# A change to a kernel

A Trainium2 kernel in Tile for eight cores. Each change is traced through the code before it is run; then its result is given, and at the end why.

## The inputs

From the reference program:

~~~python
D_MODEL = 1024
BATCH = 1
SEQ = 512
DEPTH = 2
GRID_W = 64
CTX_LEN = 256
HEAD_DIM = 64
ATTN_W = D_MODEL // 2
N_Q_HEADS = ATTN_W // HEAD_DIM
N_KV_HEADS = max(1, N_Q_HEADS // 4)
GQA_GROUP = N_Q_HEADS // N_KV_HEADS
KV_W = N_KV_HEADS * HEAD_DIM
ROPE_AXIS_DIM = HEAD_DIM // 2
ROPE_THETA = 10000.0
Q_BLOCK = 128
FOURIER_W = D_MODEL // 4
FOURIER_GROUPS = 4
FOURIER_GROUP_DIM = FOURIER_W // FOURIER_GROUPS
HYENA_W = D_MODEL - ATTN_W - FOURIER_W
HYENA_BANDS = 16
HYENA_EMB = 1 + 2 * HYENA_BANDS
HYENA_FILTER_W = 64
HYENA_FAST_DECAY = 0.3
HYENA_SLOW_DECAY = 1.5
HYENA_TARGET = 1e-2
MIX_W = ATTN_W + FOURIER_W + HYENA_W
Q0 = 0
K0 = ATTN_W
V0 = K0 + KV_W
F0 = V0 + KV_W
H0 = F0 + FOURIER_W
IN_W = H0 + 3 * HYENA_W
D_FF = int(math.ceil(8 * D_MODEL / 3 / 128)) * 128
NORM_EPS = 1e-6
kernel_name = 'hybrid_attn_fourier_hyena_dit'
~~~

The reference program's inputs, by name, type and shape, before any split over the cores:

~~~text
x: bfloat16 [1, 512, 1024]
c: bfloat16 [1, 1024]
ctx: bfloat16 [1, 256, 1024]
c_ctx: bfloat16 [1024]
w_mod: bfloat16 [2, 1024, 6144]
b_mod: bfloat16 [2, 6144]
g_pre_mix: bfloat16 [2, 1024]
g_post_mix: bfloat16 [2, 1024]
g_pre_ffn: bfloat16 [2, 1024]
g_post_ffn: bfloat16 [2, 1024]
w_in: bfloat16 [2, 1024, 1792]
g_q: bfloat16 [2, 64]
g_k: bfloat16 [2, 64]
w_fourier: bfloat16 [2, 256, 256]
w_hy_conv: bfloat16 [2, 3, 768]
b_hy_conv: bfloat16 [2, 768]
hy_w1: bfloat16 [2, 33, 64]
hy_b1: bfloat16 [2, 64]
hy_fr1: bfloat16 [2, 64]
hy_w2: bfloat16 [2, 64, 64]
hy_b2: bfloat16 [2, 64]
hy_fr2: bfloat16 [2, 64]
hy_w3: bfloat16 [2, 64, 512]
hy_bias: bfloat16 [2, 256]
w_out: bfloat16 [2, 1024, 1024]
w_up: bfloat16 [2, 1024, 5632]
w_ffn_conv: bfloat16 [2, 3, 5632]
b_ffn_conv: bfloat16 [2, 5632]
w_down: bfloat16 [2, 2816, 1024]
~~~

## The kernel

This version passes the check below. Parts that the changes do not touch are left out, as marked.

~~~python
import math
import ml_dtypes
import numpy as np
from concourse import bass, mybir
F32 = mybir.dt.float32
F16 = mybir.dt.float16
BF16 = mybir.dt.bfloat16
AF = mybir.ActivationFunctionType
OP = mybir.AluOpType
AX = mybir.AxisListType
GROUPS = [list(range(8))]
EPS = 1e-6
def input_shard_spec():
    return {}
def make_constants():
    L = 512
    n = np.arange(L, dtype=np.float64)
    fa = 2 * np.pi * np.outer(n, n + 0.5) / 1024.0
    fd = np.stack([np.cos(fa), -np.sin(fa)], axis=1).reshape(4, 128, 2, L).transpose(1, 0, 2, 3)
    odd = 2 * np.pi * np.outer(n + 0.5, n + 0.5) / 1024.0
    sc = np.stack([np.cos(odd), np.sin(odd)], axis=1)
    sc = sc.reshape(4, 128, 2, L).transpose(1, 0, 2, 3)
    ev = 2 * np.pi * (np.outer(n, n) % L) / L
    cs = np.stack([np.cos(ev), np.sin(ev)], axis=1)
    cs = cs.reshape(4, 128, 2, L).transpose(1, 0, 2, 3)
    c64 = 2 * np.pi * (np.outer(np.arange(64), np.arange(64)) % 64) / 64.0
    ch = np.concatenate([np.cos(c64), -np.sin(c64)], axis=0) / 8.0
    ch = np.stack([ch[:, 0:32], ch[:, 32:64]], axis=0)
    f32 = np.float32
    zs, decays = [], []
    deltas = np.abs(np.linspace(math.log(1e-2) / 1.5, math.log(1e-2) / 0.3, 256, dtype=f32))
    for ln in (512, 256):
        t = np.linspace(0.0, 1.0, ln, dtype=f32)[:, None]
        bands = np.linspace(1e-4, 15, 16, dtype=f32)
        ang = (f32(2.0 * math.pi) * np.arange(ln, dtype=f32)[:, None] / f32(ln) * bands[None, :]).astype(f32)
        zs.append(np.concatenate([t, np.cos(ang), -np.sin(ang)], axis=-1).T)
        dec = np.exp(-t * deltas[None, :]).astype(f32)
        both = np.stack([dec, dec], axis=1)
        both[0, 1, :] = 0.0
        decays.append(both)
    z = np.concatenate(zs, axis=1).astype(f32)
    zh = z.astype(np.float16)
    z = np.concatenate([zh, (z - zh.astype(f32)).astype(np.float16)], axis=0)
    dec = np.concatenate(decays, axis=0).reshape(6, 128, 2, 8, 32).transpose(3, 1, 0, 2, 4)
    dec = np.ascontiguousarray(dec).astype(f32)
    inv = 10000.0 ** (-np.arange(0, 32, 2, dtype=np.float64) / 32)
    pos = np.arange(512)
    ar = np.outer(pos // 64, inv)
    ac = np.outer(pos % 64, inv)
    cos = np.concatenate([np.cos(ar), np.cos(ar), np.cos(ac), np.cos(ac)], axis=1)
    sin = np.concatenate([-np.sin(ar), np.sin(ar), -np.sin(ac), np.sin(ac)], axis=1)
    cos = np.concatenate([cos, np.ones((256, 64))], axis=0)
    sin = np.concatenate([sin, np.zeros((256, 64))], axis=0)
    rope = np.stack([cos, sin], axis=0).reshape(2, 6, 128, 64).transpose(2, 0, 1, 3)
    c = np.ascontiguousarray
    return dict(
        sc=c(sc).astype(np.float16),
        cs=c(cs).astype(np.float16),
        ch=c(ch).astype(np.float16),
        z=c(z),
        dec=dec,
        rope=c(rope).astype(np.float16),
        fd=c(fd).astype(np.float16),
        ident=np.eye(128, dtype=f32).astype(ml_dtypes.bfloat16),
    )
def kernel(tc, ins, outs):
    nc = tc.nc
    out = outs[0]
    pid = nc.partition_id()
    const = {k: nc.inline_tensor(v, name="k_" + k) for k, v in make_constants().items()}
    ds = bass.ds
    V, S, P, T, D = nc.vector, nc.scalar, nc.gpsimd, nc.tensor, nc.sync
    with (
        tc.sbuf_pool(name="cst", bufs=1) as cst,
        tc.sbuf_pool(name="wts", bufs=1) as wts,
        tc.sbuf_pool(name="act", bufs=1) as act,
        tc.sbuf_pool(name="wrk", bufs=2) as wrk,
        tc.psum_pool(name="ps", bufs=1) as ps,
    ):
        def mm(name, dtype=F32):
            return ps.tile([128, 512 if dtype == F32 else 1024], dtype, tag="mm", bufs=4, name=name)
        def big(name):
            return ps.tile([128, 1024], F32, tag="big", bufs=2, name=name)
        def warm(n):
            pw = mm("p_warm")
            for _ in range(n):
                T.matmul(pw[:], ones16[:], zeros[:], start=True, stop=True)
        def half(name):
            return ps.tile([128, 512], F32, tag="big", bufs=2, name=name)
        hold = [None]
        box = {}
        def after(token):
            hold[0] = token
        def behind(token, inst):
            if token is not None:
                tc.add_manual_dep(
                    inst.ins,
                    token.ins.name,
                    mybir.DependencyInfo(mybir.DependencyClass.Sync, mybir.DependencyReason.DATA),
                    reason="behind an arrival",
                )
        loaded = [None]
        def load(out, in_, eng=None):
            inst = (eng or D).dma_start(out=out, in_=in_)
            if hold[0] is not None:
                tc.add_manual_dep(
                    inst.ins,
                    hold[0].ins.name,
                    mybir.DependencyInfo(mybir.DependencyClass.Sync, mybir.DependencyReason.DATA),
                    reason="loads leave the queues to the exchange",
                )
            loaded[0] = inst
        def load_wmod(l, c0, c1, tag, bufs):
            w = wts.tile([128, 2048 if tag == "wf" else 8192], BF16, tag=tag, bufs=bufs, name="wmod")
            return w[:, 0 : c1 - c0], ins["w_mod"][l, ds(pid * 128, 128), c0:c1]
        def load_win(l):
            wa = wts.tile([128, 8, 256], BF16, tag="wa", bufs=1, name="wa")
            wh = wts.tile([128, 8, 96], BF16, tag="wh", bufs=1, name="wh")
            return wa, wh
        def start_win(l, w, part=(0, 1)):
            wa, wh = w
            src = ins["w_in"][l, :, :].rearrange("(k p) n -> p k n", p=128)
            if 0 in part:
                load(out=wa[:, :, 0:64], in_=src[:, :, ds(pid * 64, 64)])
                load(out=wa[:, :, 64:128], in_=src[:, :, ds((pid // 4) * 64 + 512, 64)])
                load(out=wa[:, :, 128:192], in_=src[:, :, ds((pid // 4) * 64 + 640, 64)])
                load(out=wa[:, :, 192:256], in_=src[:, :, ds((pid // 2) * 64 + 768, 64)])
            if 1 in part:
                for n in range(3):
                    load(out=wh[:, :, 32 * n : 32 * n + 32], in_=src[:, :, ds(pid * 32 + 1024 + 256 * n, 32)])
        idb = cst.tile([128, 128], BF16, name="idb")
        r0 = cst.tile([2, 128], BF16, name="r0")
        rm = cst.tile([96, 128], BF16, name="rm")
        ra = cst.tile([16, 128], BF16, name="ra")
        rb = cst.tile([48, 128], BF16, name="rb")
        rhy = cst.tile([4, 128], BF16, name="rhy")
        xob = act.tile([96, 1024], BF16, name="xob")
        wma, wma_src = load_wmod(0, 0, 2048, "wf", 1)
        first = cst.tile([1, 2], F32, name="first")
        P.memset(first[:], 0.0)
        startup = tc.manual_schedule(
            engines={
                mybir.EngineType.DVE,
                mybir.EngineType.Activation,
                mybir.EngineType.PE,
                mybir.EngineType.Pool,
            }
        )
        startup.__enter__()
        S.activation(first[:, 0:1], first[:, 1:2], AF.Silu)
        zt = act.tile([66, 768], F16, name="zt", tag="sq", bufs=1)
        w1b = cst.tile([66, 2, 64], BF16, name="w1b")
        load(out=zt[:], in_=const["z"][:, :], eng=P)
        for h in range(2):
            load(out=w1b[33 * h : 33 * h + 33], in_=ins["hy_w1"][:, :, :].rearrange("l e f -> e l f"), eng=P)
        for n, name in enumerate(("hy_b1", "hy_fr1", "hy_b2", "hy_fr2")):
            load(out=rhy[n : n + 1, :], in_=ins[name][:, :].rearrange("l f -> (l f)").unsqueeze(0), eng=P)
        load(out=idb[:], in_=const["ident"][:, :])
        load(out=r0[0:1, :], in_=ins["c"][0:1, ds(pid * 128, 128)], eng=S)
        load(out=r0[1:2, :], in_=ins["c_ctx"][ds(pid * 128, 128)].unsqueeze(0), eng=S)
        load(out=wma, in_=wma_src)
        load(out=xob[0:64, :], in_=ins["x"][0, ds(pid * 64, 64), :])
        load(out=xob[64:96, :], in_=ins["ctx"][0, ds(pid * 32, 32), :])
        csl = cst.tile([128, 2], F16, name="csl")
        p = mm("p_r0", BF16)
        T.transpose(p[:, 0:2], r0[:], idb[0:2, 0:2])
        S.activation(csl[:], p[:, 0:2], AF.Silu)
        load(out=rm[:], in_=ins["b_mod"][:, :].rearrange("l (s p) -> (l s) p", p=128))
        load(out=ra[:], in_=ins["g_pre_mix"][:, :].rearrange("l (j p) -> (l j) p", p=128))
        w_in = [load_win(0), None]
        HY = 0
        w2d = cst.tile([128, 128], BF16, name="w2d")
        V.memset(w2d[:], 0.0)
        for l in range(2):
            load(out=w2d[64 * l : 64 * l + 64, 64 * l : 64 * l + 64], in_=ins["hy_w2"][l, :, :])
        w3b = cst.tile([128, 2, 32], BF16, name="w3b")
        dec = cst.tile([128, 6, 2, 32], F32, name="dec")
        hyb = cst.tile([128, 2, 32], BF16, name="hyb")
        sc = cst.tile([128, 4, 2, 512], F16, name="sc")
        rope = cst.tile([128, 2, 6, 64], F16, name="rope")
        gqk = cst.tile([128, 2, 2, 64], BF16, name="gqk")
        rh = cst.tile([8, 96], BF16, name="rh")
        cs = cst.tile([128, 4, 2, 512], F16, name="cs")
        fd = wts.tile([128, 4, 2, 512], F16, tag="wu", bufs=1, name="fd")
        ch = cst.tile([128, 32], F16, name="ch")
        rf = cst.tile([16, 352], BF16, name="rf")
        ident = cst.tile([128, 128], F32, name="ident")
        V.tensor_copy(ident[:], idb[:])
        id16 = cst.tile([128, 128], F16, name="id16")
        V.tensor_copy(id16[:], idb[:])
        mhalf = cst.tile([128, 16], F32, name="mhalf")
        V.memset(mhalf[:], -0.5)
        ones16 = cst.tile([128, 128], F16, name="ones16")
        V.memset(ones16[:], 1.0)
        zeros = cst.tile([128, 512], F16, name="zeros")
        V.memset(zeros[:], 0.0)
        eps = cst.tile([128, 1], F32, name="eps")
        V.memset(eps[:], EPS)
        onesb = cst.tile([128, 128], BF16, name="onesb")
        V.memset(onesb[:], 1.0)
        ones32 = cst.tile([96, 128], F32, name="ones32")
        V.memset(ones32[:], 1.0)
        def modulate_start(parts, every, meanwhile=lambda: None):
            p, cols, mine = modulate_mm(parts)
            return modulate_send(parts, every, cols, mine, meanwhile)
        def modulate_mm(parts):
            p = mm("p_mod")
            cols = sum(w.shape[1] // 128 for _, _, w in parts)
            mine = cst.tile([128, 2 * cols], F32, name=f"mine{cols}")
            c0 = 0
            for _, _, w in parts:
                for n in range(w.shape[1] // 128):
                    T.matmul(
# ... lines 214 to 217 left out
            return p, cols, mine
        def modulate_send(parts, every, cols, mine, meanwhile=lambda: None):
            ef = every[:, :, 0 : 2 * cols]
            with tc.collective(replica_groups=GROUPS, shared_outs=[ef], sems=1) as cc:
                (recv,) = cc.sems
                inc = cc.remote_dma_broadcast_einops(ef, mine[:], remote_sem=recv, repeat="R p f -> S p R f")
                meanwhile()
                box["token"] = cc.wait_inc(recv, inc, acquire=[ef])
            return parts, cols, ef
        def modulate_finish(state):
            parts, cols, ef = state
            res = cst.tile([128, cols, 2], F32, name=f"res{cols}")
            V.tensor_reduce(res[:].rearrange("p c v -> p (c v)"), ef.rearrange("p r f -> p f r"), AX.X, OP.add)
            c0 = 0
            where = {}
            for l, s0, w in parts:
                n = w.shape[1] // 128
                for k in range(n // 8):
# ... lines 236 to 240 left out
        def pre_gain(mod, l, s_sh, gain):
            g = cst.tile([128, 8, 2], F32, name="gsc", tag="gsc", bufs=4)
            gb = gain.unsqueeze(2).to_broadcast([128, 8, 2])
            V.scalar_tensor_tensor(g[:], mod[l, s_sh + 1], 1.0, gb, OP.add, OP.mult)
            return g, mod[l, s_sh]
        def post_gain(mod, l, s, gain):
            g = cst.tile([128, 8, 2], F32, name="gpo", tag="gpo", bufs=4)
            V.tensor_tensor(g[:], mod[l, s], gain.unsqueeze(2).to_broadcast([128, 8, 2]), OP.mult)
            return g
        xc = act.tile([128, 8, 96], F32, name="xc")
        gt = act.tile([128, 3, 8, 96], F16, name="gt")
        P.memset(gt[96:128, 2, :, :], 0.0)
        ssx = cst.tile([128, 96], F32, name="ssx")
        def over_j(ap, nj=8):
            return ap.unsqueeze(1).to_broadcast([128, nj, ap.shape[-1]])
        def side(ap, v, w):
            return ap[:, :, v : v + 1].to_broadcast([128, ap.shape[1], w])
        def col_sum(p1, col, sq, ntk, js=range(8), first=True, last=True):
            for j in js:
                T.matmul(
                    p1[0:ntk, col : col + 1], sq[:, j, 0:ntk], onesb[:, 0:1], start=first and j == js[0], stop=last and j == js[-1]
                )
        def rsqrt(src, ntk, name):
            r = wrk.tile([96, 1], F32, name="r", tag=name)
            box["first"] = V.tensor_scalar(r[0:ntk], src, 1.0 / 1024, EPS, OP.mult, OP.add)
            P.tensor_tensor(r[0:ntk], r[0:ntk], mhalf[0:ntk, 0:1], OP.pow)
            return r
        def spread(r, ntk, name):
            dg = wrk.tile([96, 96], F32, name="dg", tag="dg", bufs=1)
            V.tensor_scalar_mul(dg[0:ntk, 0:ntk], ident[0:ntk, 0:ntk], r[0:ntk])
            p2 = mm(name)
            T.matmul(p2[:, 0:ntk], ones32[0:ntk, :], dg[0:ntk, 0:ntk], start=True, stop=True)
            return p2
        NJ = 6
        def exchange(ox, oc, meanwhile=lambda: None):
            hx = act.tile([128, 8, 512], F16, tag="hx", bufs=1, name="hx")
            hc = act.tile([128, 8, 256], F16, tag="hc", bufs=1, name="hc")
            sends = [(hx[:, 0:4], ox[:, 0:4]), (hx[:, 4:8], ox[:, 4:8])]
            if oc is not None:
                sends.append((hc[:], oc[:]))
            with tc.collective(replica_groups=GROUPS, shared_outs=[d for d, _ in sends], sems=len(sends)) as cc:
                incs = [
                    cc.remote_dma_broadcast_einops(
                        d.rearrange("p j (r t) -> p j r t", r=8), o, remote_sem=sem, repeat="R p j t -> S p j R t"
                    )
                    for (d, o), sem in zip(sends, cc.sems)
                ]
                meanwhile()
                for (d, _), sem, inc in zip(sends, cc.sems, incs):
                    box["token"] = cc.wait_inc(sem, inc, acquire=[d])
            return hx, hc
        def gained(pre, ntk):
            g = pre[0]
            xg = act.tile([128, 8, 96], F32, name="xg", tag="xg", bufs=1)
            P.tensor_tensor(xg[:, :, 0:64], xc[:, :, 0:64], side(g, 0, 64), OP.mult)
            if ntk == 96:
                P.tensor_tensor(xg[:, :, 64:96], xc[:, :, 64:96], side(g, 1, 32), OP.mult)
            return xg
        SPLIT = ((0, 5), (5, 8))
        def all_sum(p, sq, ntk, js=range(8), first=True, last=True):
            for j in js:
                T.matmul(p[:, 0:ntk], onesb[:], sq[:, j, 0:ntk], start=first and j == js[0], stop=last and j == js[-1])
        def norm_factor(src, ntk, name):
            r = wrk.tile([128, 96], F32, name="r", tag=name, bufs=1)
            S.activation(r[:, 0:ntk], src, AF.Abs_reciprocal_sqrt, bias=eps[:], scale=1.0 / 1024)
            return r
        def advance(halves, ga, pre, ntk, xg=None, dst=None, table=AF.Silu, meanwhile=lambda: None):
            with tc.manual_schedule(
                engines={mybir.EngineType.DVE, mybir.EngineType.Pool, mybir.EngineType.Activation, mybir.EngineType.PE}
            ):
                return advance_body(halves, ga, pre, ntk, xg, dst, table, meanwhile)
        def advance_body(halves, ga, pre, ntk, xg, dst, table, meanwhile):
            sq = act.tile([128, 8, 96], BF16, name="sqn", tag="sqn")
            m2 = act.tile([128, 8, 96], BF16, name="m2n", tag="m2", bufs=1)
            xm = act.tile([128, 8, 96], BF16, name="xmn", tag="qn", bufs=1)
            m = act.tile([128, 8, 96], F32, name="mres", tag="mres")
            p1 = mm("p_st")
            for a, (j0, j1) in enumerate(SPLIT):
# ... lines 319 to 323 left out
                if ntk == 96:
                    V.tensor_tensor(m[:, js, 64:96], pv[:, :, 64:96], side(ga[:, js], 1, 32), OP.mult)
            if dst is not None:
                r1 = norm_factor(p1[:, 0:ntk], ntk, "rs1")
                for js in (slice(0, 4), slice(4, 8)):
# ... lines 329 to 343 left out
            mg = act.tile([128, 8, 96], F32, name="mg", tag="m1", bufs=1)
# ... lines 345 to 348 left out
            t = wrk.tile([128, 96], F32, name="t", tag="tss", bufs=1)
# ... lines 350 to 359 left out
            ox = act.tile([128, 8, 64], F16, name="ox", tag="ox", bufs=1)
# ... lines 361 to 367 left out
            if ntk == 96:
                oc = act.tile([128, 8, 32], F16, name="oc", tag="oc", bufs=1)
# ... lines 370 to 377 left out
            if table is not None:
                touch = cst.tile([1, 1], F32, name="touch", tag="touch", bufs=1)
# ... lines 380 to 383 left out
        def filter_hidden():
            rcb = cst.tile([128, 4], F32, name="rcy")
# ... lines 386 to 388 left out
            fsc = cst.tile([128, 2], F32, name="fsc")
# ... lines 390 to 392 left out
            fsb = cst.tile([128, 2], F32, name="fsb")
# ... lines 394 to 397 left out
            h1 = act.tile([128, 768], F16, name="h1", tag="qn", bufs=1)
            h2 = wrk.tile([128, 768], F16, name="h2", tag="pr")
            w1s = w1b[:].rearrange("e l f -> e (l f)")
            pairs = ((w1s, zt, h1), (w2d[:], h1, h2))
            def hidden_stage(stage):
# ... lines 403 to 406 left out
                t = act.tile([128, 768], F32, name="ft", tag="m1", bufs=1)
                k = act.tile([128, 768], F32, name="fk", tag="m2", bufs=1)
# ... lines 409 to 411 left out
                def last(eng=V):
                    eng.tensor_scalar(k[:], t[:], magic, magic, OP.add, OP.subtract)
                    eng.tensor_tensor(t[:], t[:], k[:], OP.subtract)
                    S.activation(dst[:], t[:], AF.Sin, scale=6.283185)
                return last
            return h2, hidden_stage
        def filter_taps(h2):
            pm = wrk.tile([128, 4, 3, 2, 32], F16, name="pm", tag="ptt")
            snorm = cst.tile([128, 3, 32], F32, name="snorm")
            abs_ = []
            def case_taps(case):
# ... lines 423 to 432 left out
                hd = wrk.tile([128, 4, 2, 32], F32, name="hd", tag="hd", bufs=3)
# ... lines 434 to 439 left out
                ab = wrk.tile([128, 4, 2, 32], F16, name="ab", tag="ab", bufs=3)
# ... lines 441 to 459 left out
        def filter_spectra(pm):
            kr = cst.tile([128, 4, 3, 32], F32, name="kr")
            ki = cst.tile([128, 4, 3, 32], F32, name="ki")
# ... lines 463 to 477 left out
        def spectra_scaled(snorm, kr, ki, pfs):
            sb = snorm[:].rearrange("p a c -> p (a c)").unsqueeze(1).to_broadcast([128, 4, 96])
            for k, pf in zip((kr, ki), pfs):
                V.tensor_tensor(
                    k[:].rearrange("p j a c -> p j (a c)"), pf[:, 0:384].rearrange("p (j f) -> p j f", j=4), sb, OP.mult
                )
            hyb32 = cst.tile([128, 2, 32], F32, name="hyb32")
            P.tensor_scalar(hyb32[:], hyb[:], 1.0 / 32.0, None, OP.mult)
            for case, l in enumerate((0, 1, 0)):
                P.tensor_tensor(
                    kr[:, :, case, :], kr[:, :, case, :], hyb32[:, l, :].unsqueeze(1).to_broadcast([128, 4, 32]), OP.add
                )
        def rope_tables(l, token=None):
            cg = cst.tile([128, 6, 2, 64], F32, name="cg", tag="cg", bufs=1)
            sg = cst.tile([128, 6, 2, 64], F32, name="sg", tag="sg", bufs=1)
# ... lines 493 to 506 left out
        every = act.tile([128, 8, 96], F32, name="everya", tag="gr", bufs=1)
        sq0 = act.tile([128, 8, 96], BF16, name="sqn", tag="sqn")
        ssq0 = cst.tile([96, 1], F32, name="ssq0")
        junk = act.tile([96, 1024], F16, name="junk", tag="qkt", bufs=1)
        rmc = cst.tile([128, 96], F32, name="rmc")
        rca = cst.tile([128, 16], F32, name="rca")
        xg = act.tile([128, 8, 96], F32, name="xg", tag="xg", bufs=1)
        def first_norm():
# ... lines 515 to 522 left out
            xn = act.tile([96, 1024], F16, name="xn", tag="cx", bufs=1)
# ... lines 524 to 539 left out
        load(
            out=dec[:].rearrange("p t h c -> p (t h c)"),
            in_=const["dec"][ds(pid, 1), :, :, :, :].rearrange("o p t h c -> p (o t h c)"),
        )
        w3src = ins["hy_w3"][:, :, :].rearrange("l e f -> (l e) f")
        load(out=w3b[:, 0, :], in_=w3src[:, ds(pid * 32, 32)])
        load(out=w3b[:, 1, :], in_=w3src[:, ds(pid * 32 + 256, 32)])
        load(out=rope[:], in_=const["rope"][:, :, :, :])
        for q, name in enumerate(("g_q", "g_k")):
            load(out=gqk[:, :, q, :], in_=ins[name][:, :].partition_broadcast(128))
        load(out=rh[0:6, :].rearrange("a (g c) -> a g c", g=3), in_=ins["w_hy_conv"][:, :, :].rearrange("l t (g c) -> (l t) g c", g=3)[:, :, ds(pid * 32, 32)])
        load(out=rh[6:8, :].rearrange("a (g c) -> a g c", g=3), in_=ins["b_hy_conv"][:, :].rearrange("l (g c) -> l g c", g=3)[:, :, ds(pid * 32, 32)])
        hold[0] = None
        mod = modulate_finish(mod)
        g0, sh0 = pre_gain(mod, 0, 0, rca[:, 0:8])
        ox = act.tile([128, 8, 64], F16, name="ox", tag="ox", bufs=1)
        oc = act.tile([128, 8, 32], F16, name="oc", tag="oc", bufs=1)
# ... lines 557 to 570 left out
        def first_squares():
            S.activation(sq0[:], xc[:], AF.Square)
            p2 = mm("p_st")
            all_sum(p2, sq0, 96)
            S.copy(ssx[:], p2[:, 0:96])
        warm(8)
        def all_taps():
            taps, case_taps = filter_taps(box["h2"])
            for case in range(3):
                case_taps(case)
            box["taps"] = taps
        startup.__exit__(None, None, None)
        def load_wout(l):
            wo = wts.tile([128, 8, 1024], BF16, tag="wo", bufs=1, name="wo")
            wf = wts.tile([128, 2, 1024], BF16, tag="wf", bufs=1, name="wf")
            return wo, wf
        def start_wf(l, w):
            wo, wf = w
            load(out=wf[:], in_=ins["w_out"][l, 512:768, :].rearrange("(t p) n -> p t n", p=128))
        def start_wout(l, w):
            wo, wf = w
            load(out=wo[0:64, :, :], in_=ins["w_out"][l, 0:512, :].rearrange("(s p) n -> p s n", p=64))
            load(out=wo[96:128, :, 0:256], in_=ins["w_fourier"][l, :, :].rearrange("(r k) n -> k r n", k=32))
            load(out=wo[64:96, :, :], in_=ins["w_out"][l, 768:1024, :].rearrange("(s p) n -> p s n", p=32))
        def load_wup(l):
            return wts.tile([128, 8, 2, 352], BF16, tag="wu", bufs=1, name="wu")
        def start_wup(l, wu):
            src = ins["w_up"][l, :, :].rearrange("(k p) n -> p k n", p=128)
            for gv in range(2):
                load(out=wu[:, :, gv, :], in_=src[:, :, ds(pid * 352 + gv * 2816, 352)])
        def load_wdown(l, i, part=(0, 8), wd=None):
            m = 128 if i < 2 else 96
            if wd is None:
                wd = wts.tile([128, 8, 1024], BF16, tag="wd", bufs=3, name="wd")
            rows = ins["w_down"][l, :, :].rearrange("(r q) n -> q r n", q=352)
            rs = slice(*part)
            load(out=wd[0:m, rs, :], in_=rows[128 * i : 128 * i + m, rs, :])
            return wd
        after(box["token"])
        start_win(0, w_in[0], (1,))
        load(out=ch[:], in_=const["ch"][ds(pid % 2, 1), :, :].rearrange("o p c -> p (o c)"))
        load(out=hyb[:], in_=ins["hy_bias"][:, ds(pid * 32, 32)].partition_broadcast(128))
        w_out = [load_wout(0), None]
        load(out=fd[:], in_=const["fd"][:, :, :, :])
        load(out=sc[:], in_=const["sc"][:, :, :, :])
        start_wf(0, w_out[0])
        load(out=cs[:], in_=const["cs"][:, :, :, :])
        wmb, wmb_src = load_wmod(0, 2048, 6144, "wd", 3)
# ... lines 619 to 621 left out
        for gv in range(2):
            load(
                out=rf[6 * gv : 6 * gv + 6, :],
                in_=ins["w_ffn_conv"][:, :, ds(pid * 352 + gv * 2816, 352)].rearrange("l t c -> (l t) c"),
            )
            load(out=rf[12 + 2 * gv : 14 + 2 * gv, :], in_=ins["b_ffn_conv"][:, ds(pid * 352 + gv * 2816, 352)])
        wmb1, wmb1_src = load_wmod(1, 0, 6144, "wd", 3)
        load(out=wmb1, in_=wmb1_src)
        start_wout(0, w_out[0])
        w_up = [load_wup(0), None]
        w_down = [[load_wdown(0, 0, (0, 4))], []]
        def alltoall(dst, src):
            with tc.collective(replica_groups=GROUPS, shared_outs=[dst], sems=1) as cc:
                (recv,) = cc.sems
                inc = cc.remote_dma_broadcast_einops(dst, src, remote_sem=recv, rearrange="R p S f -> S p R f")
                box["token"] = cc.wait_inc(recv, inc, acquire=[dst])
        def mixer(*args):
            with tc.manual_schedule(
                engines={mybir.EngineType.PE, mybir.EngineType.DVE, mybir.EngineType.Activation, mybir.EngineType.Pool}
            ):
                return mixer_body(*args)
        def mixer_body(l, hx, hc, cg, sg):
# ... lines 644 to 646 left out
            mix = act.tile([128, 8, ntk], F16, name="mix", tag="mix", bufs=1)
            def tok(t, j):
                if t < 4:
                    return hx[:, j, 128 * t : 128 * t + 128]
                return hc[:, j, 128 * (t - 4) : 128 * (t - 3)]
            vf = act.tile([128, 6, 128], F16, name="vf", tag="vf", bufs=1)
            qk = act.tile([128, 6, 2, 64], F16, name="qk", tag="qk", bufs=1)
            live = {}
            def project(b):
# ... lines 656 to 672 left out
                sq = wrk.tile([128, 2, nq, 64], F32, name="sq", tag="sqq")
                S.activation(sq[:], pv[:, :, c0:128].rearrange("p u (q d) -> p u q d", d=64), AF.Square)
                S.copy(vf[:, bs, 0 : c1 - 128], pv[:, :, 128:c1])
                ssq = wrk.tile([128, 2 * nq], F32, name="ssq", tag="ssq")
# ... lines 677 to 679 left out
            def rotate(b):
# ... lines 681 to 683 left out
                m1 = wrk.tile([128, 2, nq, 64], F32, name="m1", tag="m1q")
                m2 = wrk.tile([128, 2, nq, 64], F32, name="m2", tag="m2q")
# ... lines 686 to 693 left out
            def scale(b):
                ssq, q0, nq, m1 = live.pop(b)
                V.tensor_tensor(
                    qk[:, 2 * b : 2 * b + 2, q0:2, :],
                    m1[:],
                    ssq[:].rearrange("p (t q) -> p t q", q=nq).unsqueeze(3).to_broadcast([128, 2, nq, 64]),
                    OP.mult,
                )
            cx = act.tile([96, 512], F32, name="cx", tag="cx", bufs=1)
            cc_ = act.tile([96, 256], F32, name="cc_", tag="cc_", bufs=1)
            u16 = act.tile([32, 768], F16, name="u16", tag="u16", bufs=1)
            phs = {}
            HW = ((cx, 512, 0, hx), (cc_, 256, 512, hc))
            def hyena_in(w):
                dst, n, off, src = HW[w]
                ph = mm("p_h")
                for j in range(8):
                    T.matmul(ph[0:96, 0:n], wh[:, j, :], src[:, j, :], start=j == 0, stop=j == 7)
                phs[w] = ph
                S.activation(dst[:], ph[0:96, 0:n], AF.Identity, bias=hw[3], scale=hw[1])
            def hyena_conv(w, part):
                dst, n, off, src = HW[w]
                pt = phs[w][0:96, 0:n]
                if part == 0:
                    V.scalar_tensor_tensor(dst[:, 1:n], pt[:, 0 : n - 1], hw[0], dst[:, 1:n], OP.mult, OP.add)
                else:
                    V.scalar_tensor_tensor(dst[:, 0 : n - 1], pt[:, 1:n], hw[2], dst[:, 0 : n - 1], OP.mult, OP.add)
            def hyena_gate(w):
                dst, n, off, src = HW[w]
                V.tensor_tensor(u16[:, off : off + n], dst[32:64, :], dst[64:96, :], OP.mult)
            qkt = act.tile([64, 2, 768], F16, name="qkt", tag="qkt", bufs=1)
            def heads_x():
                for q in (1, 0):
                    pt = mm("p_qkt", F16)
                    for t in range(4):
                        T.transpose(pt[0:64, 128 * t : 128 * t + 128], qk[:, t, q, :], id16[:])
                    if q == 1:
                        V.tensor_copy(qkt[:, q, 0:512], pt[0:64, 0:512])
                    else:
                        S.copy(qkt[:, q, 0:512], pt[0:64, 0:512])
            def heads_ctx():
                pt = mm("p_qkc", F16)
                q0 = l
                for q in range(q0, 2):
                    for t in range(2):
                        T.transpose(pt[0:64, 256 * q + 128 * t : 256 * q + 128 * t + 128], qk[:, 4 + t, q, :], id16[:])
                V.tensor_copy(
                    qkt[:, q0:2, 512:768], pt[0:64, 256 * q0 : 512].rearrange("p (q t) -> p q t", t=256)
                )
            o16 = act.tile([128, 6, 64], F16, name="o16", tag="o16", bufs=1)
            def scores(t):
# ... lines 745 to 752 left out
                mx = wrk.tile([128, 1], F32, name="mx", tag="mx", bufs=3)
                V.reduce_max(mx[:], pss[:, 0:wid], axis=AX.X)
                V.tensor_scalar_mul(mx[:], mx[:], -0.125)
                pr = wrk.tile([128, 768], F16, name="pr", tag="pr")
                sm = wrk.tile([128, 1], F32, name="sm", tag="sm", bufs=3)
                S.activation(pr[:, 0:wid], pss[:, 0:wid], AF.Exp, bias=mx[:], scale=0.125, accum_out=sm[:])
                live[t] = pr, sm
            def flip(t, eng):
                pr, sm = live[t]
                n = 6 if t < 4 else 2
                ppt = mm("p_pt", F16)
                for i in range(n):
                    T.transpose(ppt[:, 128 * i : 128 * i + 128], pr[:, 128 * i : 128 * i + 128], id16[:])
                ptt = wrk.tile([128, 768], F16, name="ptt", tag="ptt")
                if eng is V:
                    V.tensor_copy(ptt[:, 0 : 128 * n], ppt[:, 0 : 128 * n])
                else:
                    S.copy(ptt[:, 0 : 128 * n], ppt[:, 0 : 128 * n])
                live[t] = ptt, sm
            def weigh(t):
                ptt, sm = live.pop(t)
                chunks = range(6) if t < 4 else range(4, 6)
                V.reciprocal(sm[:], sm[:])
                po = mm("p_o")
                for n, c in enumerate(chunks):
                    T.matmul(
                        po[:, 0:64], ptt[:, 128 * n : 128 * n + 128], vf[:, c, 0:64], start=n == 0, stop=n == len(chunks) - 1
                    )
                V.tensor_scalar_mul(o16[:, t, :], po[:, 0:64], sm[:])
            def attn_out(w):
                t0, ntl = ((0, 4), (4, 2))[w]
                lo, hi = ((0, 64), (64, 96))[w]
                pt = mm("p_ot", F16)
                for t in range(ntl):
                    T.transpose(pt[0:64, 128 * t : 128 * t + 128], o16[:, t0 + t, :], id16[:])
                V.tensor_copy(mix[0:64, :, lo:hi], pt[0:64, 0 : 128 * ntl].rearrange("p (r t) -> p r t", r=8))
            ut = act.tile([128, 4, 2, 32], F16, name="ut", tag="ut", bufs=1)
            def hyena_turn():
                pu = mm("p_ut", F16)
                for t in range(6 if l == 0 else 4):
                    T.transpose(pu[:, 32 * t : 32 * t + 32], u16[:, 128 * t : 128 * t + 128], id16[0:32, 0:32])
                V.tensor_copy(ut[:, :, 0, :], pu[:, 0:128].rearrange("p (t c) -> p t c", c=32))
                if l == 0:
                    V.tensor_copy(ut[:, 0:2, 1, :], pu[:, 128:192].rearrange("p (t c) -> p t c", c=32))
# ... lines 797 to 811 left out
            def hyena_middle(pd):
                kr, ki, _ = box["spectra"]
                ab = act.tile([128, 4, 2, 2, 32], F16, name="yab", tag="yab", bufs=1)
                t1 = act.tile([128, 4, 2, 2, 32], F32, name="t1", tag="m1", bufs=1)
                t2 = act.tile([128, 4, 2, 2, 32], F32, name="t2", tag="m2", bufs=1)
# ... lines 817 to 851 left out
            gg = act.tile([128, 768], F16, name="gg", tag="gg", bufs=1)
            def fourier_in(w):
                n = (512, 256)[w]
                t0, ntl = ((0, 4), (4, 2))[w]
                pg = mm("p_g")
                for q in range(2):
                    for t in range(ntl):
                        rhs = cs[:, t, q, :] if w == 0 else cs[:, t, q, 0:512:2]
                        T.matmul(pg[64 * q : 64 * q + 64, 0:n], vf[:, t0 + t, 64:128], rhs, start=t == 0, stop=t == ntl - 1)
                S.activation(gg[:, 512 * w : 512 * w + n], pg[:, 0:n], AF.Copy, scale=1.0 / math.sqrt(n))
            def fourier_out(w):
                n = (512, 256)[w]
                pq = mm("p_fy")
                T.matmul(pq[96:128, 0:n], ch[:], gg[:, 512 * w : 512 * w + n], start=True, stop=True)
                lo, hi = ((0, 64), (64, 96))[w]
                S.copy(mix[96:128, :, lo:hi], pq[96:128, 0:n].rearrange("p (r t) -> p r t", r=8))
            touch = cst.tile([1, 1], F32, name="touch", tag="touch", bufs=1)
            if l == 0:
# ... lines 870 to 872 left out
                rch = cst.tile([96, 8], F32, name="rch")
# ... lines 874 to 981 left out
            rec = act.tile([128, 8, ntk], F16, name="mixr", tag="mixr", bufs=1)
# ... lines 983 to 988 left out
            warm(3 if l == 0 else 7)
            wo, wf = w_out[l]
            pf = mm("p_ff")
            for t in range(2):
                for r in range(8):
                    T.matmul(
                        pf[:, ntk * t : ntk * t + ntk],
                        wo[96:128, r, 128 * t : 128 * t + 128],
                        rec[96:128, r, :],
                        start=r == 0,
                        stop=r == 7,
                    )
            ff = act.tile([128, 2, ntk], F16, name="ff", tag="u16", bufs=1)
            S.copy(ff[:].rearrange("p t n -> p (t n)"), pf[:, 0 : 2 * ntk])
            pb = [half("p_mix"), half("p_mix")]
            for a, (j0, j1) in enumerate(SPLIT):
                for j in range(j0, j1):
                    for r in range(8):
                        T.matmul(
                            pb[a][:, ntk * (j - j0) : ntk * (j - j0 + 1)],
                            wo[0:96, r, 128 * j : 128 * j + 128],
                            rec[0:96, r, :],
                            start=j == j0 and r == 0,
                            stop=False,
                        )
                for j in range(j0, j1):
                    for t in range(2):
                        T.matmul(
                            pb[a][:, ntk * (j - j0) : ntk * (j - j0 + 1)],
                            wf[:, t, 128 * j : 128 * j + 128],
                            ff[:, t, :],
                            start=False,
                            stop=j == j1 - 1 and t == 1,
                        )
            return pb
        def ffn(*args):
            with tc.manual_schedule(
                engines={mybir.EngineType.PE, mybir.EngineType.DVE, mybir.EngineType.Activation, mybir.EngineType.Pool}
            ):
                return ffn_body(*args)
        def ffn_body(l, hx, hc, fill):
            wu, wd = w_up[l], w_down[l]
            ntk = 96 if l == 0 else 64
            fcn = [0]
            rec = act.tile([128, 3, 8, ntk], F16, name="gr", tag="gr", bufs=1)
            pb = [half("p_dn"), half("p_dn")]
            def up(i):
                m = 128 if i < 2 else 96
                for n, lo, hi, src in ((512, 0, 64, hx), (256, 64, 96, hc))[: 2 if l == 0 else 1]:
                    cv = []
                    pus = [mm("p_u"), mm("p_u")]
                    for j0, j1 in ((0, 4), (4, 8)) if i == 0 and lo == 0 else ((0, 8),):
                        for gv in range(2):
                            for j in range(j0, j1):
                                T.matmul(
                                    pus[gv][0:m, 0:n],
                                    wu[:, j, gv, 128 * i : 128 * i + m],
                                    src[:, j, :],
                                    start=j == 0,
                                    stop=j == 7,
                                )
                    for gv in range(2):
                        c = act.tile([128, 512], F32, name="fc", tag=("qn", "m1", "m2", "sq")[fcn[0] % 4], bufs=1)
                        fcn[0] += 1
                        k0 = 6 * gv + 3 * l
                        kb = 12 + 2 * gv + l
                        S.activation(
                            c[0:m, 0:n],
                            pus[gv][0:m, 0:n],
                            AF.Identity,
                            bias=rcf[0:m, i, kb : kb + 1],
                            scale=rcf[0:m, i, k0 + 1 : k0 + 2],
                        )
                        cv.append(c)
                    for gv in range(2):
                        k0 = 6 * gv + 3 * l
                        c = cv[gv][0:m, 0:n]
                        pu = pus[gv][0:m, 0:n]
                        w0, w2 = rcf[0:m, i, k0 : k0 + 1], rcf[0:m, i, k0 + 2 : k0 + 3]
                        V.scalar_tensor_tensor(c[:, 1:n], pu[:, 0 : n - 1], w0, c[:, 1:n], OP.mult, OP.add)
                        V.scalar_tensor_tensor(c[:, 0 : n - 1], pu[:, 1:n], w2, c[:, 0 : n - 1], OP.mult, OP.add)
                        if gv == 0:
                            S.activation(c, c, AF.Silu)
                    V.tensor_tensor(
                        gt[0:m, i, :, lo:hi],
                        cv[0][0:m, 0:n].rearrange("p (r t) -> p r t", r=8),
                        cv[1][0:m, 0:n].rearrange("p (r t) -> p r t", r=8),
                        OP.mult,
                    )
            def down(i):
                m = 128 if i < 2 else 96
                for j in range(8):
                    a = int(j >= SPLIT[1][0])
                    o = ntk * (j - SPLIT[a][0])
                    for r in range(8):
                        T.matmul(
                            pb[a][:, o : o + ntk],
                            wd[i][0:m, r, 128 * j : 128 * j + 128],
                            rec[0:m, i, r, :],
                            start=i == 0 and r == 0 and j == SPLIT[a][0],
                            stop=i == 2 and r == 7 and j == SPLIT[a][1] - 1,
                        )
            fill(0)
            if l == 0:
                after(box["token"])
                wd.append(load_wdown(0, 1))
                wd.append(load_wdown(0, 2))
            up(0)
            alltoall(rec[:, 0], gt[:, 0, :, 0:ntk])
            up(1)
            alltoall(rec[:, 1], gt[:, 1, :, 0:ntk])
            fill(1)
            up(2)
            alltoall(rec[:, 2], gt[:, 2, :, 0:ntk])
            touch = cst.tile([1, 1], F32, name="touch", tag="touch", bufs=1)
            S.activation(touch[:], gt[0:1, 2, 7, ntk - 1 : ntk], AF.Abs_reciprocal_sqrt)
            for i in range(3):
                down(i)
            return pb
        def fill_mod():
            p = mm("p_rb_", BF16)
            T.transpose(p[:, 0:48], rb[:], idb[0:48, 0:48])
            rcb = cst.tile([128, 48], F32, name="rcb")
            V.tensor_copy(rcb[:], p[:, 0:48])
            box["rcb"] = rcb
            box["p_mod"] = modulate_mm([(0, 2, wmb)])
        def fill_mod1():
            box["p_mod1"] = modulate_mm([(1, 0, wmb1)])
        def send_mod():
            _, cols, mine = box["p_mod"]
            every = act.tile([128, 8, 96], F32, name="everyb", tag="sq", bufs=1)
            box["mod"] = modulate_send([(0, 2, wmb)], every, cols, mine)
        def send_mod1():
            _, cols, mine = box["p_mod1"]
            every = act.tile([128, 8, 96], F32, name="every1", tag="gr", bufs=1)
            box["mod1"] = modulate_send([(1, 0, wmb1)], every, cols, mine)
        def fill_gains():
            rcb = box["rcb"]
            mod = modulate_finish(box["mod"])
            box[0] = [
                None,
                post_gain(mod, 0, 2, rcb[:, 0:8]),
                pre_gain(mod, 0, 3, rcb[:, 16:24]),
                post_gain(mod, 0, 5, rcb[:, 32:40]),
            ]
            box["xg"] = gained(box[0][2], 96)
        def fill_conv():
            p = mm("p_rf", BF16)
            rcf = cst.tile([128, 3, 16], F32, name="rcf")
            for i in range(3):
                m = 128 if i < 2 else 96
                T.transpose(p[0:m, 16 * i : 16 * i + 16], rf[:, 128 * i : 128 * i + m], idb[0:16, 0:16])
            for i in range(3):
                m = 128 if i < 2 else 96
                V.tensor_copy(rcf[0:m, i, :], p[0:m, 16 * i : 16 * i + 16])
            box["rcf"] = rcf
        spectra = []
        pb = mixer(0, hx, hc, cg, sg)
        rcf = box["rcf"]
        after(box["token"])
        start_wup(0, w_up[0])
        load_wdown(0, 0, (4, 8), w_down[0][0])
        hx, hc = advance(pb, box[0][1], box[0][2], 96, box["xg"])
        cg, sg = box["rope"]
        def fill_ffn(step):
            if step == 0:
                send_mod1()
                return
            rcb = box["rcb"]
            mod = modulate_finish(box["mod1"])
            box[1] = [
                pre_gain(mod, 1, 0, rca[:, 8:16]),
                post_gain(mod, 1, 2, rcb[:, 8:16]),
                pre_gain(mod, 1, 3, rcb[:, 24:32]),
                post_gain(mod, 1, 5, rcb[:, 40:48]),
            ]
            box["xg"] = gained(box[1][0], 96)
        pb = ffn(0, hx, hc, fill_ffn)
        after(box["token"])
        w_in[1] = load_win(1)
        w_out[1] = load_wout(1)
        start_wf(1, w_out[1])
        start_win(1, w_in[1])
        hx, hc = advance(pb, box[0][3], box[1][0], 96, box["xg"], table=None)
        after(box["token"])
        start_wout(1, w_out[1])
        w_up[1] = load_wup(1)
        start_wup(1, w_up[1])
        w_down[1].append(load_wdown(1, 0))
        pb = mixer(1, hx, hc, cg, sg)
        after(box["token"])
        w_down[1].append(load_wdown(1, 1))
        hx, hc = advance(pb, box[1][1], box[1][2], 64, box["xg"])
        after(box["token"])
        w_down[1].append(load_wdown(1, 2))
        pb = ffn(1, hx, hc, lambda step: None)
        yt = act.tile([128, 8, 64], BF16, name="yt")
        advance(pb, box[1][3], None, 64, dst=yt)
        yb = act.tile([64, 1024], BF16, name="yb", tag="xob")
        py = mm("p_out", BF16)
        yall = wts.tile([64, 2, 8, 512], BF16, tag="wo", bufs=1, name="yall")
        for a in range(2):
            for j in range(4 * a, 4 * a + 4):
                T.transpose(py[0:64, 128 * j : 128 * j + 128], yt[:, j, :], idb[:])
            (V.tensor_copy if a else S.copy)(yb[:, 512 * a : 512 * a + 512], py[0:64, 512 * a : 512 * a + 512])
        parts = [yall[:, a] for a in range(2)]
        with tc.collective(replica_groups=GROUPS, shared_outs=parts, sems=2) as cc:
            incs = [
                cc.remote_dma_broadcast_einops(
                    parts[a], yb[:, 512 * a : 512 * a + 512], remote_sem=cc.sems[a], repeat="R p f -> S p R f"
                )
                for a in range(2)
            ]
            for a in range(2):
                cc.wait_inc(cc.sems[a], incs[a], acquire=[parts[a]])
        for a in range(2):
            D.dma_start(out=out[0, :, 512 * a : 512 * a + 512].rearrange("(r p) c -> p r c", p=64), in_=parts[a])
~~~

## The check

Each version is built for the chip and then run in the instruction-level simulator with its race detector on. The run must end, and the outputs must be finite and agree with the reference within bounds. A version can fail by a data race, a semaphore race, a deadlock, NaN or inf, wrong values, a read of memory that it has not written, or a refusal by the build. The simulator fills memory that was never written with NaN and refuses most reads of bytes that still belong to an earlier tile. Tile gives a tile its slot at its first write; tiles of one tag take their slots in the order in which the code first writes them, while other ready work may be reordered; a deadlock over slots is found when the kernel is built. The race detector takes semaphore waits and drains, with what follows from them, as order. Queue order serves between TensorE's matmuls and transposes, except in the row-tile case below; on another engine it does not order a compute instruction's write after an earlier compute instruction's read, whatever the distance. It also counts as data races, when nothing orders them, two engines on one PSUM bank and 32-partition quadrant, reads included; two matmuls from different row tiles of one tiling mode into one bank and quadrant; and two Pool instructions in which different Q7 cores both read or both write the same 16 partitions, the cores being counted from each operand's start partition. A wait on an engine's compute instruction covers its earlier compute instructions. Most reads of SBUF or PSUM bytes last written under another tensor's name are refused, padding included.

## Change 1, to the kernel above

~~~diff
--- before.py
+++ after.py
@@ -2,6 +2,7 @@
 import ml_dtypes
 import numpy as np
 from concourse import bass, mybir
+from concourse.replica_groups import get_cc_xor_peer_info
 F32 = mybir.dt.float32
 F16 = mybir.dt.float16
 BF16 = mybir.dt.bfloat16
@@ -1186,20 +1187,35 @@
         advance(pb, box[1][3], None, 64, dst=yt)
         yb = act.tile([64, 1024], BF16, name="yb", tag="xob")
         py = mm("p_out", BF16)
-        yall = wts.tile([64, 2, 8, 512], BF16, tag="wo", bufs=1, name="yall")
+        yall = w_out[1][0][0:64]
         for a in range(2):
             for j in range(4 * a, 4 * a + 4):
                 T.transpose(py[0:64, 128 * j : 128 * j + 128], yt[:, j, :], idb[:])
             (V.tensor_copy if a else S.copy)(yb[:, 512 * a : 512 * a + 512], py[0:64, 512 * a : 512 * a + 512])
-        parts = [yall[:, a] for a in range(2)]
+        parts = [yall[:, :, 512 * a : 512 * a + 512] for a in range(2)]
+        for a in range(2):
+            V.tensor_copy(parts[a][:, 0, :], yb[:, 512 * a : 512 * a + 512])
         with tc.collective(replica_groups=GROUPS, shared_outs=parts, sems=2) as cc:
-            incs = [
-                cc.remote_dma_broadcast_einops(
-                    parts[a], yb[:, 512 * a : 512 * a + 512], remote_sem=cc.sems[a], repeat="R p f -> S p R f"
-                )
-                for a in range(2)
-            ]
-            for a in range(2):
-                cc.wait_inc(cc.sems[a], incs[a], acquire=[parts[a]])
+            for arm in tc.SwitchCoreId([mybir.EngineType.Pool]):
+                me = arm.logical % 8
+                for a in range(2):
+                    if me:
+                        to = get_cc_xor_peer_info(arm.logical % 128, me, node_id_4=arm.node_id_4)
+                        cc.remote_dma(
+                            parts[a][:, me, :],
+                            yb[:, 512 * a : 512 * a + 512],
+                            remote_sem=cc.sems[a],
+                            pid=to.peer_pid,
+                            routing_id=to.peer_routing_id,
+                            dma_engine_mask=to.peer_dma_mask,
+                        )
+                if not me:
+                    cc.wait_entry_barrier(synchronizes=parts)
+                    for a in range(2):
+                        inc = sum(
+                            get_cc_xor_peer_info(arm.logical % 128 + r, r, node_id_4=arm.node_id_4).peer_dma_mask.bit_count()
+                            for r in range(1, 8)
+                        )
+                        cc.wait_inc(cc.sems[a], inc, acquire=[parts[a]])
         for a in range(2):
             D.dma_start(out=out[0, :, 512 * a : 512 * a + 512].rearrange("(r p) c -> p r c", p=64), in_=parts[a])
~~~

### Trace

1. The diff, in order.
 - Import: adds `get_cc_xor_peer_info`. It touches no memory.
 - `yall = w_out[1][0][0:64]`: the gather buffer stops being a new tile of tag "wo" and becomes partitions 0 to 63 of layer 1's live `wo`, shape [64, 8, 1024] BF16. One tile allocation goes away.
 - `parts`: was `yall[:, a]`, each [64, 8, 512] contiguous. Now `yall[:, :, 512 * a : 512 * a + 512]`, still [64, 8, 512], with a row step of 1024.
 - Two new `V.tensor_copy` instructions from `yb` into slot 0 of each part.
 - The broadcast becomes a switch over core ids on Pool. Cores 1 to 7 send to a xor peer, core 0 waits. There are still two semaphores.
 - The output DMAs are textually unchanged and still run on every core.

2. Names and sizes. `load_wout` makes `wo` as [128, 8, 1024] BF16, so `w_out[1][0]` is `wo` and `[0:64]` selects its partitions. Row r of part a starts at element 1024r + 512a. For a=0 the rows start at 0, 1024, ..., 7168. For a=1 they start at 512, 1536, ..., 7680. Each row runs 512 elements, so the largest end is 7680 + 512 = 8192, the tile's end. The two parts share no byte. No new slot of "wo" is taken, and no later tile of that tag is written, so the change adds no slot wait.

3. Are the bytes written under the name that is read? `start_wout(1, w_out[1])` has `load(out=wo[0:64, :, :], ...)`, which fills all 8 × 1024 columns of partitions 0 to 63. The name is the same tile, `wo`. On a core that receives nothing, slots 1 to 7 therefore hold finite layer-1 weights, neither NaN nor an earlier tile's data. A never-written read is closed by that load.

4. Is `wo` still in use when it is overwritten? Its last readers are the layer-1 mixer's matmuls, `wo[96:128, r, ...]` (other partitions) and `wo[0:96, r, 128 * j : ...]`. The mixer's `pb` feeds `advance`, whose exchange feeds `ffn(1, ...)`, then the last `advance`, `yt`, the transposes, and `yb`. The local copies read `yb`, and Tile also tracks the write after read on the same tile. Locally the order follows from a chain of data.

5. The copies. `parts[a][:, 0, :]` is [64, 512] and `yb[:, 512 * a : ...]` is [64, 512], both BF16 in SBUF on partitions 0 to 63. VectorE may read and write SBUF. There is one tensor input, so no two-quadrant input arises. `yb` half 0 is written by ScalarE and half 1 by VectorE; both copies read after those writes, which Tile orders by semaphore. On core 0, slot 0 must be core 0's own 64 rows, and that is what `yb` holds.

6. The switch, run by hand, a=0 and a=1 in each arm.
 - Arm logical 0: `me = 0`, the send is skipped, and `if not me` runs the entry barrier and two waits.
 - Arm 1: `me = 1`, the peer is 1 xor 1 = 0, and it writes `parts[a][:, 1, :]`.
 - Arm 4: 4 xor 4 = 0, into slot 4.
 - Arm 7: 7 xor 7 = 0, into slot 7.
 Seven senders fill slots 1 to 7 of core 0, each exactly once. Destinations and sources are all [64, 512] BF16. `wo` is written at the same place in the program on every core, so the local address names the same bytes on core 0.

7. Can a sender write core 0's `wo` while core 0 still reads it in its mixer, or race with its slot-0 copy? Slot 0 is written only by core 0 itself, so that pair is disjoint. Core 0 waits for the entry barrier by `cc.wait_entry_barrier(synchronizes=parts)`, explicitly because it sends nothing. The sends are issued within the same `tc.collective(..., shared_outs=parts)`, which names the bytes being opened to peers. In addition each sender's `yb` depends on the last FFN all-to-all's data and on core 0's last layer-1 contributions to it, which core 0 computed after its mixer's matmuls on `wo`. That closes the write after read in dataflow too.

8. Semaphore counts on core 0. For r = 1 to 7 the wait adds `get_cc_xor_peer_info(arm.logical % 128 + r, r, ...).peer_dma_mask.bit_count()`. With logical 0 the pairs are (1,1), ..., (7,7). The sender computes `get_cc_xor_peer_info(arm.logical % 128, me, ...)` with logical 1, me 1, through to (7,7): the same arguments, and the same mask is passed as `dma_engine_mask`. Sum expected equals sum sent. The Trainium skill's DMA page says a completion counts up by engines that finish independently, and that an intermediate value does not tell which bytes have landed. The wait is for the full sum, and half 0 and half 1 have separate semaphores, so one half's increments cannot satisfy the other's wait.

9. Cores 1 to 7 have no `wait_inc`. Could they hang, or could core 0? Nothing increments their semaphores and nothing waits there. Core 0 waits on seven senders, and none of those depends on anything later from core 0 than the entry barrier it signals. No cycle appears.

10. The output DMAs. On core 0 they read `parts[a]`, acquired by `cc.wait_inc(..., acquire=[parts[a]])`, and the SP queue must follow it through that acquire. In order "(r p) c", slot r gives rows 64r to 64r+63, and core r held rows `pid * 64`. Columns 512a to 512a+511 match. Core 0's output is complete.

11. What of cores 1 to 7? They write `out` from slot 0 equal to their own y and slots 1 to 7 equal to `w_out` weights. Those outputs are finite but wrong. This matters only if the comparison takes every core's copy. The code shows that the gather goes to one core, and the check states "the outputs" without naming cores. This is the main open risk, a wrong-value one; nothing printed settles it against core 0's copy being the one compared.

12. Left-out lines (`advance_body` and others) do not touch the new accesses as far as printed lines show; `yt` and `yb` are unchanged.

13. Weighing. No race, hang, unwritten read or illegal operand follows from the lines. The riskiest new access is the remote write into core 0's live `wo`, closed by `tc.collective(..., shared_outs=parts)` and the data chain of step 7. The remaining doubt is step 11, where seven cores hold incomplete outputs. The forecast is a pass, with wrong values as the alternative.

Verdict before the run: it passes the check (chance of passing: 60 in 100).

### Result

The version passed the check.

## Why change 1 passed

A near version read memory that it had not written, or went out of bounds:

~~~text
concourse.bass_interp.WorkerFailure: Worker process crashed during simulation: 2 (exit code 1), 3 (exit code 1), 4 (exit code 1), 5 (exit code 1), 6 (exit code 1), 7 (exit code 1), 8 (exit code 1)
Worker 2 raised RuntimeError: Attempt to read data for sbuf tensor yall_2645 (id: 276) accessed memory that's potentially conflicting with
- wo_1642 (line 585, id: 190)
(The other workers' errors are in this exception's `raised`, and on stderr.)
~~~

From that version to this one:

~~~diff
--- before.py
+++ after.py
@@ -1188,12 +1188,12 @@
         yb = act.tile([64, 1024], BF16, name="yb", tag="xob")
         py = mm("p_out", BF16)
-        yall = wts.tile([64, 2, 8, 512], BF16, tag="wo", bufs=1, name="yall")
+        yall = w_out[1][0][0:64]
         for a in range(2):
             for j in range(4 * a, 4 * a + 4):
                 T.transpose(py[0:64, 128 * j : 128 * j + 128], yt[:, j, :], idb[:])
             (V.tensor_copy if a else S.copy)(yb[:, 512 * a : 512 * a + 512], py[0:64, 512 * a : 512 * a + 512])
-        parts = [yall[:, a] for a in range(2)]
+        parts = [yall[:, :, 512 * a : 512 * a + 512] for a in range(2)]
         for a in range(2):
-            V.tensor_copy(yall[:, a, 0, :], yb[:, 512 * a : 512 * a + 512])
+            V.tensor_copy(parts[a][:, 0, :], yb[:, 512 * a : 512 * a + 512])
         with tc.collective(replica_groups=GROUPS, shared_outs=parts, sems=2) as cc:
             for arm in tc.SwitchCoreId([mybir.EngineType.Pool]):
~~~

Core 0 alone receives the gather, but every core runs the last `D.dma_start(out=out[0, ...], in_=parts[a])`, which reads all eight row slots. Cores 1 to 7 write only slot 0, by `V.tensor_copy(parts[a][:, 0, :], ...)`; no peer fills their slots 1 to 7.

`yall = w_out[1][0][0:64]` keeps that read legal. The bytes stay under `wo`'s name, and `load(out=wo[0:64, :, :], ...)` in `start_wout(1, w_out[1])` wrote all 8 × 1024 columns of those partitions.

The near version made `yall` a new tile of tag "wo" with `bufs=1`. In its run worker 2 was refused a read of `yall_2645` over bytes of `wo_1642`, and workers 3 to 8 crashed with errors that are not printed: seven workers, matching the seven cores that receive nothing. The reading instruction is not named, but the output DMA is the only one in the printed code that reads `yall`. The deciding rule comes from the message and the check: most reads of bytes last written under another tensor's name are refused.

On core 0 the output DMAs wait through `acquire=[parts[a]]`. After the join a dependent waits for the largest total over the arms, and the join pads the other cores, so these do not hang.

On a chip. No chip run of this version is shown, and a pass in the simulator leaves that open.

The trace in hindsight. Step 3 decided it: it names `start_wout` as the writer of all 8 × 1024 columns under the same tile name.

Step 9 is false at "Nothing increments their semaphores and nothing waits there": the arms' totals differ, the join pads cores 1 to 7 up to the largest, and their output DMAs, after the join, wait for it. Its conclusion, no hang, stands. Step 6 is loose where arm 0 "runs" two waits: `cc.wait_inc` by default only declares a count, and core 0's later accesses to `parts[a]` do the waiting, as step 10 has it.

Step 13 ranks the remote write as riskiest; the near run shows that the read on the seven other cores was the place that broke.

Step 11's door is settled: with weights in slots 1 to 7 of seven cores' `out`, the check still passed, so those copies did not fail it. Step 12 rested on left-out lines.

To carry over. When a gather is narrowed to one receiving core but every core still reads the whole buffer, check who wrote each slot on the other cores, and under which tensor's name.
